# A change to a kernel

A Trainium2 kernel in Tile. Each change is traced through the code before it is run; then its result is given, and at the end why.

## The inputs

From the reference program:

~~~python
D_MODEL = 1024
BATCH = 1
SEQ = 2048
DEPTH = 2
N_A_LAYERS = DEPTH // 2
N_B_LAYERS = DEPTH - N_A_LAYERS
LRU_WIDTH = D_MODEL * 3 // 2
LRU_BLOCKS = 16
LRU_BLOCK_W = LRU_WIDTH // LRU_BLOCKS
CONV_WIDTH = 4
LRU_C = 8.0
N_Q_HEADS = 16
N_KV_HEADS = 2
GROUP = N_Q_HEADS // N_KV_HEADS
HEAD_DIM = 64
ATT_WIDTH = N_Q_HEADS * HEAD_DIM
WINDOW = 128
BLOCK = 128
EPS = 1e-6
kernel_name = "yoco_rglru_swa_sink_alibi_trunk"
_drawn_inputs = setup_inputs
def setup_inputs(seed: int = 0) -> dict:
    key = jax.random.key(seed)
    ks = jax.random.split(key, 20)
    nA, nB, R, D = N_A_LAYERS, N_B_LAYERS, LRU_WIDTH, D_MODEL
    f32 = jnp.float32
    nrm = lambda k, shape, s: jax.random.normal(k, shape, f32) * s
    x = jax.random.normal(ks[0], (BATCH, SEQ, D), f32)
    a_norm_g = 1.0 + nrm(ks[1], (nA, D), 0.02)
    a_w_in = nrm(ks[2], (nA, D, 2 * R), D ** -0.5)
    a_conv_w = nrm(ks[3], (nA, CONV_WIDTH, R), CONV_WIDTH ** -0.5)
    a_conv_b = nrm(ks[4], (nA, R), 0.01)
    a_gate_r_w = nrm(ks[5], (nA, LRU_BLOCKS, LRU_BLOCK_W, LRU_BLOCK_W), LRU_BLOCK_W ** -0.5)
    a_gate_r_b = nrm(ks[6], (nA, R), 0.01)
    a_gate_i_w = nrm(ks[7], (nA, LRU_BLOCKS, LRU_BLOCK_W, LRU_BLOCK_W), LRU_BLOCK_W ** -0.5)
    a_gate_i_b = nrm(ks[8], (nA, R), 0.01)
    a8 = jax.random.uniform(ks[9], (nA, R), f32, 0.9, 0.999)
    a0 = a8 ** (1.0 / LRU_C)
    a_lambda = jnp.log(a0) - jnp.log1p(-a0)
    a_w_out = nrm(ks[10], (nA, R, D), R ** -0.5)
    kv_norm_g = 1.0 + nrm(ks[11], (D,), 0.02)
    w_kv = nrm(ks[12], (D, 2 * N_KV_HEADS * HEAD_DIM), D ** -0.5)
    k_norm_g = 1.0 + nrm(ks[13], (HEAD_DIM,), 0.02)
    b_norm_g = 1.0 + nrm(ks[14], (nB, D), 0.02)
    b_w_in = nrm(ks[15], (nB, D, 2 * ATT_WIDTH), D ** -0.5)
    q_norm_g = 1.0 + nrm(ks[16], (nB, HEAD_DIM), 0.02)
    sinks = nrm(ks[17], (nB, N_Q_HEADS), 0.5)
    b_w_out = nrm(ks[18], (nB, ATT_WIDTH, D), ATT_WIDTH ** -0.5)
    return {"x": x, "a_norm_g": a_norm_g, "a_w_in": a_w_in, "a_conv_w": a_conv_w,
            "a_conv_b": a_conv_b, "a_gate_r_w": a_gate_r_w, "a_gate_r_b": a_gate_r_b,
            "a_gate_i_w": a_gate_i_w, "a_gate_i_b": a_gate_i_b, "a_lambda": a_lambda,
            "a_w_out": a_w_out, "kv_norm_g": kv_norm_g, "w_kv": w_kv, "k_norm_g": k_norm_g,
            "b_norm_g": b_norm_g, "b_w_in": b_w_in, "q_norm_g": q_norm_g, "sinks": sinks,
            "b_w_out": b_w_out}
def setup_inputs(seed=0):
    import zlib
    import numpy as np
    out = dict(_drawn_inputs(seed))
    spreads = {}
    factors = {'a_norm_g': 5.232,
     'a_gate_r_b': 8.0,
     'a_gate_i_b': 8.0,
     'kv_norm_g': 8.0,
     'k_norm_g': 8.0,
     'b_norm_g': 8.0,
     'q_norm_g': 8.0,
     'sinks': 64.0}
    for name, (base, spread) in spreads.items():
        noise = np.random.default_rng([zlib.crc32(name.encode()), seed]).standard_normal(out[name].shape)
        drawn = base * np.exp(spread * noise) if base else spread * noise
        out[name] = __import__('jax').numpy.asarray(drawn.astype(out[name].dtype))
    for name, factor in factors.items():
        out[name] = (out[name] * factor).astype(out[name].dtype)
    return out
~~~

## The kernel

This version passes the check below.

~~~python
import itertools
import math
from contextlib import ExitStack
import numpy as np
import concourse.bass as bass
import concourse.tile as tile
from concourse import mybir
from concourse.masks import make_identity
from concourse._compat import with_exitstack
F32 = mybir.dt.float32
F16 = mybir.dt.float16
BF16 = mybir.dt.bfloat16
I32 = mybir.dt.int32
U32 = mybir.dt.uint32
AF = mybir.ActivationFunctionType
ALU = mybir.AluOpType
AX = mybir.AxisListType
P = 128
S = 2048
D = 1024
R = 1536
NB = S // P
KD = D // P
KR = R // P
CH = 512
NCH = S // CH
NTRI = 4
HEADS = 16
HD = 64
EPS = 1e-6
GCOLS = 576
NEG = -3.0e38
GAP_QK, GAP_SOFT, GAP_PT, NORM_AT, SPLIT_AT = 700.0, 8000.0, 9500.0, 0, 5
RATE = (3, 2, 2, 2)
LN2_15 = 15.0 * math.log(2.0)
DEBUG = ()
@with_exitstack
def trunk(ctx, tc, x, wA, gw, par, gains, woA, wkv, wB, woB, vec, alib, out, dbg=None):
    nc = tc.nc
    dbg = dbg or {}
    act, dve, pool, pe = nc.scalar, nc.vector, nc.gpsimd, nc.tensor
    cp = ctx.enter_context(tc.tile_pool(name="cp", bufs=1))
    wp = ctx.enter_context(tc.tile_pool(name="wp", bufs=1))
    xpool = ExitStack()
    xp = xpool.enter_context(tc.tile_pool(name="xn", bufs=1))
    tmp = [xp]
    dr = ctx.enter_context(tc.tile_pool(name="dr", bufs=1, space=bass.MemoryType.DRAM))
    psA = ExitStack()
    tpb = [2]
    psum = [psA.enter_context(tc.tile_pool(name="psA", bufs=1, space=bass.MemoryType.PSUM))]
    id16 = xp.tile([P, P], F16, name="id16")
    make_identity(nc, id16)
    id32 = xp.tile([P, P], F32, name="id32")
    make_identity(nc, id32)
    ones = cp.tile([P, P], F32, name="ones")
    dve.memset(ones, 1.0)
    mhalf = cp.tile([P, HEADS], F32, name="mhalf")
    dve.memset(mhalf, -0.5)
    gain = xp.tile([P, 3 * KD], F32, name="gain")
    nc.sync.dma_start(gain, gains)
    gabs = xp.tile([P, 3 * KD], F32, name="gabs")
    dve.scalar_tensor_tensor(gabs, gain, -1.0, gain, ALU.mult, ALU.max)
    pr = xp.tile([P, KR, 8], F32, name="pr")
    nc.sync.dma_start(pr, par.rearrange("p (t c) -> p t c", c=8))
    yD = dr.tile([NB, P, KR, P], F32, name="yD")
    x1D = dr.tile([NB, P, D], F32, name="x1D")
    def pst(shape, dt, tag, name, bufs):
        return psum[0].tile(shape, dt, tag=tag, name=name, bufs=bufs)
    cnt = [0]
    def uniq(s):
        cnt[0] += 1
        return f"{s}_{cnt[0]}"
    def floor2(mx, n, keep):
        tp = pst([n, P], F32, "tp", uniq("f2t"), 2)
        pe.transpose(tp, mx, id32)
        m1 = xp.tile([n, 1], F32, tag="f2m", name=uniq("f2m"), bufs=2)
        dve.tensor_reduce(m1, tp, AX.X, ALU.max)
        m2 = xp.tile([n, 1], F32, tag="f2n", name=uniq("f2n"), bufs=2)
        dve.tensor_scalar(m2, m1, 1e-30, None, ALU.max)
        m3 = xp.tile([n, 1], F32, tag="f2o", name=uniq("f2o"), bufs=2)
        dve.tensor_scalar(m3.bitcast(U32), m2.bitcast(U32), 0x7F800000, None, ALU.bitwise_and)
        dg = xp.tile([n, n], F32, tag="f2d", name=uniq("f2d"), bufs=2)
        dve.tensor_scalar(dg, id32[:n, :n], m3, None, ALU.mult)
        bp = pst([P, n], F32, "tp", uniq("f2b"), 2)
        pe.matmul(bp, ones[:n, :], dg, start=True, stop=True)
        dve.tensor_copy(keep, bp)
    def col(name, n=1):
        return tmp[0].tile([P, n], F32, tag=f"{name}{n}", name=uniq(name), bufs=2)
    def mm(o, lhsT, rhs, start, stop):
        pe.matmul(o, lhsT, rhs, start=start, stop=stop, skip_group_check=True)
    cb2 = xp.tile([P, 2], F32, name="cb2")
    cneg = xp.tile([P, KR], F32, name="cneg")
    chalf = xp.tile([P, KR], F32, name="chalf")
    def conv_bounds():
        cabs = xp.tile([P, KR, 5], F32, name="cabs")
        dve.scalar_tensor_tensor(cabs, pr[:, :, 0:5], -1.0, pr[:, :, 0:5], ALU.mult, ALU.max)
        csum = xp.tile([P, KR], F32, name="csum")
        dve.tensor_reduce(csum, cabs[:, :, 0:4], AX.X, ALU.add)
        cmx = xp.tile([P, 2], F32, name="cmx")
        dve.tensor_reduce(cmx[:, 0:1], csum, AX.X, ALU.max)
        dve.tensor_reduce(cmx[:, 1:2], cabs[:, :, 4], AX.X, ALU.max)
        floor2(cmx, 2, cb2)
    def decay():
        nlam = xp.tile([P, KR], F32, name="nlam")
        lamv = pr[:, :, 7]
        dve.tensor_scalar(nlam, lamv, -1.0, None, ALU.mult)
        nal = xp.tile([P, KR], F32, name="nal")
        dve.tensor_tensor(nal, nlam, lamv, ALU.min)
        ee = xp.tile([P, KR], F32, name="ee")
        act.activation(ee, nal, AF.Exp)
        e2 = xp.tile([P, KR], F32, name="e2")
        dve.tensor_scalar(e2, ee, 2.0, None, ALU.add)
        e3 = xp.tile([P, KR], F32, name="e3")
        dve.reciprocal(e3, e2)
        sv = xp.tile([P, KR], F32, name="sv")
        dve.tensor_tensor(sv, ee, e3, ALU.mult)
        s2 = xp.tile([P, KR], F32, name="s2")
        dve.tensor_tensor(s2, sv, sv, ALU.mult)
        hn = xp.tile([P, KR], F32, name="hn")
        dve.tensor_scalar(hn, s2, 1.0 / 17.0, 1.0 / 15.0, ALU.mult, ALU.add)
        for d in (13, 11, 9, 7, 5, 3, 1):
            dve.tensor_tensor(hn, hn, s2, ALU.mult)
            dve.tensor_scalar(hn, hn, 1.0 / d, None, ALU.add)
        dve.tensor_tensor(hn, hn, sv, ALU.mult)
        sp = xp.tile([P, KR], F32, name="sp")
        dve.tensor_scalar(sp, nlam, 0.0, None, ALU.max)
        dve.scalar_tensor_tensor(sp, hn, 2.0, sp, ALU.mult, ALU.add)
        dve.tensor_scalar(cneg, sp, -8.0, None, ALU.mult)
        dve.tensor_scalar(chalf, sp, 4.0, None, ALU.mult)
    def wtile(name):
        return wp.tile([P, 2, 3072], F16, tag="W", name=name, bufs=4)
    def absmax_rows(src, nk, gcol, dest):
        a = col("amx", nk)
        dve.tensor_reduce(a, src, AX.X, ALU.max, apply_absolute_value=True)
        dve.tensor_tensor(a, a, gabs[:, gcol : gcol + nk], ALU.mult)
        dve.tensor_reduce(dest, a, AX.X, ALU.max)
    def row_scales(nk, gcol, inv):
        gs = col("gs", nk)
        dve.tensor_scalar(gs, gain[:, gcol : gcol + nk], inv, 16384.0, ALU.mult, ALU.mult)
        return gs
    def split_flat(src, scale, hi, lo):
        act.activation(hi, src, AF.Copy, scale=scale)
        dve.scalar_tensor_tensor(lo, src, scale, hi, ALU.mult, ALU.subtract)
    def rstd10(ss):
        var = col("var")
        dve.tensor_scalar(var, ss, 1.0 / D, EPS, ALU.mult, ALU.add)
        rs = col("rs")
        pool.tensor_tensor(rs, var, mhalf[:, 0:1], ALU.pow)
        r10 = col("r10")
        dve.tensor_scalar(r10, rs, 1024.0, None, ALU.mult)
        return r10
    def normalize(xb, hi, lo):
        ss = col("ss")
        act.activation(lo.bitcast(BF16), xb, AF.Square, accum_out=ss)
        split_flat(xb, rstd10(ss), hi, lo)
    def transpose_to(parts, dest):
        for w in range(2):
            tp = pst([P, KD, P], F16, "tp", uniq("xt"), tpb[0])
            for k in range(KD):
                pe.transpose(tp[:, k], parts[w][:, k * P : (k + 1) * P], id16)
            if w == 0:
                act.copy(dest[:, w], tp)
            else:
                dve.tensor_copy(dest[:, w], tp)
    def flip(src, dest):
        nc.sync.dma_start_transpose(dest, src)
    def run_side(side, n):
        for _ in range(n):
            if next(side, None) is None:
                return
    def drain(g):
        for _ in g or ():
            pass
    PASSES = ((0, 0), (0, 1), (1, 0))
    p1pool = ExitStack()
    p1 = p1pool.enter_context(tc.tile_pool(name="p1", bufs=1, side="right"))
    ymx = xp.tile([P, NCH, KR], F32, name="ymx")
    xnT = [xp.tile([P, 2 * KD * CH], F16, name=f"xnT{c}") for c in range(NCH)]
    xnV = [t.rearrange("p (w k n) -> p w k n", w=2, k=KD) for t in xnT]
    uhist = xp.tile([P, KR, 3], F32, name="uhist")
    hlast = xp.tile([P, KR], F32, name="hlast")
    def stx(name, shape, dt=F32):
        return p1.tile(shape, dt, tag="st", name=uniq(name), bufs=3)
    def load_x(c, b, dst):
        nc.sync.dma_start(dst, x[c * CH + b * P : c * CH + (b + 1) * P, :])
    def turn_x(c, b, parts):
        transpose_to(parts, xnV[c][:, :, :, b * P : (b + 1) * P])
    def xparts(i):
        if i % 2 == 0:
            t = p1.tile([P, 2, D], F16, tag="xhl", name=uniq("xhl"), bufs=1)
            return t[:, 0], t[:, 1]
        return tuple(p1.tile([P, D], F16, tag=f"ri{w}", name=uniq("xri"), bufs=4) for w in range(2))
    def norm_chunk(c):
        for b in range(CH // P):
            xb = stx("xb", [P, D])
            load_x(c, b, xb)
            yield 1
            t = p1.tile([P, 2, D], F16, tag="xhl", name=uniq("xhl"), bufs=1)
            normalize(xb, t[:, 0], t[:, 1])
            flip(t.rearrange("p w d -> p (w d)"), xnV[c].rearrange("p w k n -> p (w k) n")[:, :, b * P : (b + 1) * P])
            yield 1
    def prep_part(g, part, W):
        st = []
        for h in range(2):
            t = stx("st", [P, 4, 384])
            c0 = part * R + g * 384
            nc.sync.dma_start(
                t, wA[:, c0 : c0 + 384].rearrange("(k p) c -> p k c", p=P)[:, 4 * h : 4 * h + 4]
            )
            st.append(t)
        yield 1
        mx = col("mx", 2)
        for h in range(2):
            absmax_rows(st[h], 4, 4 * h, mx[:, h : h + 1])
            yield 1
        m = col("m")
        dve.tensor_reduce(m, mx, AX.X, ALU.max)
        pw = col("pw%d" % part)
        floor2(m, 1, pw)
        inv = col("inv")
        dve.reciprocal(inv, pw)
        gs = row_scales(KD, 0, inv)
        w = wtile(uniq("w")).rearrange("p a (k c) -> p a k c", k=KD)
        W["w%d" % part], W["p%d" % part] = w, pw
        for k in range(KD):
            split_flat(st[k // 4][:, k % 4], gs[:, k : k + 1], w[:, 0, k], w[:, 1, k])
            if k % 2:
                yield 1
    def prep_gates(g, W):
        st = stx("gst", [P, 2 * GCOLS])
        nc.sync.dma_start(st, gw[g])
        yield 1
        m = col("m")
        dve.tensor_reduce(m, st, AX.X, ALU.max, apply_absolute_value=True)
        yield 1
        pw = col("pwg")
        floor2(m, 1, pw)
        inv = col("inv")
        dve.reciprocal(inv, pw)
        sc = col("gsc")
        dve.tensor_scalar(sc, inv, 16384.0, None, ALU.mult)
        w = p1.tile([P, 2, 2, GCOLS], F16, tag="gw", name=uniq("gw"), bufs=2)
        for i in range(2):
            split_flat(st[:, i * GCOLS : (i + 1) * GCOLS], sc, w[:, 0, i], w[:, 1, i])
            yield 1
        W["gt"], W["pg"] = w, pw
    def scales_x(g, W):
        px = W["p0"]
        b1 = col("b1")
        dve.tensor_scalar(b1, px, cb2[:, 0:1], 4096.0, ALU.mult, ALU.mult)
        b2 = col("b2")
        dve.scalar_tensor_tensor(b2, cb2[:, 1:2], 2.0, b1, ALU.mult, ALU.add)
        pb = col("pb")
        dve.tensor_scalar(pb.bitcast(U32), b2.bitcast(U32), 0x7F800000, None, ALU.bitwise_and)
        ipb = col("ipb")
        dve.reciprocal(ipb, pb)
        cws = col("cws")
        dve.tensor_scalar(cws, ipb, px, 1.0 / 1024.0, ALU.mult, ALU.mult)
        cbs = col("cbs")
        dve.tensor_scalar(cbs, ipb, 16384.0, None, ALU.mult)
        cw = xp.tile([P, 3, 5], F32, tag="cwS", name=uniq("cwS"), bufs=2)
        dve.tensor_scalar(cw[:, :, 0:4], pr[:, 3 * g : 3 * g + 3, 0:4], cws, None, ALU.mult)
        dve.tensor_scalar(cw[:, :, 4:5], pr[:, 3 * g : 3 * g + 3, 4:5], cbs, None, ALU.mult)
        isig = col("isig")
        dve.tensor_scalar(isig, pb, 2.0**-14, None, ALU.mult)
        W["cw"], W["isig"], W["pb"] = cw, isig, pb
    def scales_g(W):
        rsc = col("rsc")
        dve.tensor_scalar(rsc, W["pb"], W["pg"], 2.0**-28, ALU.mult, ALU.mult)
        gsc = col("gsc2")
        dve.tensor_scalar(gsc, W["p1"], 2.0**-24, None, ALU.mult)
        W["rsc"], W["gsc"] = rsc, gsc
    def prep(g, W):
        yield from prep_part(g, 0, W)
        scales_x(g, W)
        yield from prep_part(g, 1, W)
        yield from prep_gates(g, W)
        scales_g(W)
    def proj(w, j, c, name):
        o = pst([P, CH], F32, "mm", name, 6)
        n = 0
        for wi, xi in PASSES:
            for k in range(KD):
                mm(o, w[:, wi, k, j * P : (j + 1) * P], xnV[c][:, xi, k, :], n == 0, n == 3 * KD - 1)
                n += 1
        return o
    def unit(g, c, W, last=False):
        xs, hls, gss = [], [], []
        def inx(j):
            t = 3 * g + j
            o = proj(W["w0"], j, c, uniq("pu"))
            u = p1.tile([P, CH + 3], F32, tag="u", name=uniq("u"), bufs=3)
            act.copy(u[:, 3:], o)
            if c == 0:
                pool.memset(u[:, 0:3], 0.0)
            else:
                pool.tensor_copy(u[:, 0:3], uhist[:, t])
            if c + 1 < NCH:
                pool.tensor_copy(uhist[:, t], u[:, CH : CH + 3])
            xc = p1.tile([P, CH], F32, tag="xc", name=uniq("xc"), bufs=4)
            cw = W["cw"]
            dve.tensor_scalar(xc, u[:, 0:CH], cw[:, j, 0:1], cw[:, j, 4:5], ALU.mult, ALU.add)
            for d in range(1, 4):
                dve.scalar_tensor_tensor(xc, u[:, d : d + CH], cw[:, j, d : d + 1], xc, ALU.mult, ALU.add)
            hl = p1.tile([P, 2, CH], F16, tag="hl", name=uniq("hl"), bufs=4)
            act.copy(hl[:, 0], xc)
            dve.tensor_tensor(hl[:, 1], xc, hl[:, 0], ALU.subtract)
            xs.append(xc)
            hls.append(hl)
        def ing(j):
            o = proj(W["w1"], j, c, uniq("pg"))
            gs = p1.tile([P, CH], F32, tag="gs", name=uniq("gs"), bufs=4)
            act.activation(gs, o, AF.Sigmoid, scale=W["gsc"])
            dve.scalar_tensor_tensor(gs, o, W["gsc"], gs, ALU.mult, ALU.mult)
            gss.append(gs)
        def gate(w):
            gt = W["gt"]
            o = [pst([P, CH], F32, "mm", uniq("pr"), 6) for _ in range(3)]
            for j in range(3):
                for n, (wi, xi) in enumerate(PASSES):
                    mm(o[j], gt[:, wi, w, j * P : (j + 1) * P], hls[j][:, xi], n == 0, False)
            for n, (wi, xi) in enumerate(PASSES):
                mm(o[0][96:128], gt[:, wi, w, 384:416], hls[1][:, xi], False, n == 2)
                mm(o[1][0:64], gt[:, wi, w, 416:480], hls[0][:, xi], False, n == 2)
            for n, (wi, xi) in enumerate(PASSES):
                mm(o[1][64:128], gt[:, wi, w, 480:544], hls[2][:, xi], False, n == 2)
                mm(o[2][0:32], gt[:, wi, w, 544:576], hls[1][:, xi], False, n == 2)
            row = []
            for j in range(3):
                t = 3 * g + j
                v = p1.tile([P, CH], F32, tag=f"ri{w}", name=uniq("ri"), bufs=4)
                act.activation(v, o[j], AF.Sigmoid, bias=pr[:, t, 5 + w : 6 + w], scale=W["rsc"])
                row.append(v)
            return row
        def decayed(ra):
            qs = []
            for j in range(3):
                t = 3 * g + j
                q = p1.tile([P, CH], F32, tag="q", name=uniq("q"), bufs=3)
                act.activation(q, ra[j], AF.Tanh, scale=chalf[:, t : t + 1])
                qs.append(q)
            for j in range(3):
                t = 3 * g + j
                act.activation(ra[j], ra[j], AF.Exp, scale=cneg[:, t : t + 1])
            for j in range(3):
                act.activation(qs[j], qs[j], AF.Sqrt)
            return qs
        def recur(j, a, i, q):
            t = 3 * g + j
            dve.scalar_tensor_tensor(i, xs[j], W["isig"], i, ALU.mult, ALU.mult)
            dve.scalar_tensor_tensor(q, a, 1.0, q, ALU.add, ALU.mult)
            dve.tensor_tensor(i, i, q, ALU.mult)
            h = p1.tile([P, CH], F32, tag="h", name=uniq("h"), bufs=2)
            init = 0.0 if c == 0 else hlast[:, t : t + 1]
            dve.tensor_tensor_scan(h, a, i, init, ALU.mult, ALU.add)
            if c + 1 < NCH:
                pool.tensor_copy(hlast[:, t : t + 1], h[:, CH - 1 : CH])
            return h
        def emit_y(j, h):
            t = 3 * g + j
            gs = gss[j]
            dve.tensor_tensor(gs, h, gs, ALU.mult)
            dve.tensor_reduce(ymx[:, c, t : t + 1], gs, AX.X, ALU.max, apply_absolute_value=True)
            pool.dma_start(
                yD[4 * c : 4 * c + 4, :, t, :].rearrange("b p n -> p b n"),
                gs.rearrange("p (b n) -> p b n", n=P),
            )
        for j in range(3):
            inx(j)
            yield 1
        if not last:
            for j in range(3):
                ing(j)
                yield 1
            r = gate(0)
            i = gate(1)
            q = decayed(r)
            for j in range(3):
                emit_y(j, recur(j, r[j], i[j], q[j]))
        else:
            ing(0)
            yield 1
            r = gate(0)
            i = gate(1)
            q = decayed(r)
            ing(1)
            yield 1
            ing(2)
            yield 1
            for j in range(3):
                emit_y(j, recur(j, r[j], i[j], q[j]))
    W0 = {}
    part0 = prep_part(0, 0, W0)
    xs2 = [wtile(f"xs{i}").rearrange("p a c -> p (a c)").bitcast(F32) for i in range(2)]
    xb0 = [xs2[b // 3][:, (b % 3) * D : (b % 3 + 1) * D] for b in range(6)]
    load_x(0, 0, xb0[0])
    load_x(0, 1, xb0[1])
    next(part0)
    load_x(0, 2, xb0[2])
    load_x(0, 3, xb0[3])
    parts = {}
    for b in range(4):
        parts[b] = xparts(b)
        normalize(xb0[b], *parts[b])
        if b > 0:
            turn_x(0, b - 1, parts[b - 1])
        if b < 2:
            next(part0)
        if b == 1:
            next(part0)
    turn_x(0, 3, parts[3])
    drain(part0)
    conv_bounds()
    scales_x(0, W0)
    def first_side():
        yield from prep_part(0, 1, W0)
        yield from prep_gates(0, W0)
        decay()
        scales_g(W0)
    def side0():
        for c in range(1, NCH):
            yield from norm_chunk(c)
            yield "chunk"
    def w_out_scale():
        omx = xp.tile([P, KR], F32, name="omx")
        for k in range(KR):
            st = stx("wst", [P, D])
            nc.sync.dma_start(st, woA[k * P : (k + 1) * P, :])
            yield 1
            dve.tensor_reduce(omx[:, k : k + 1], st, AX.X, ALU.max, apply_absolute_value=True)
        om = col("m")
        dve.tensor_reduce(om, omx, AX.X, ALU.max)
        yield 1
        floor2(om, 1, pwo)
        iwo = xp.tile([P, 1], F32, name="iwo")
        dve.reciprocal(iwo, pwo)
        dve.tensor_scalar(swo, iwo, 16384.0, None, ALU.mult)
    wo = []
    def w_out_prep(q):
        w = wtile(uniq("wo")).rearrange("p a (k c) -> p a k c", k=3)
        wo.append(w)
        for k in range(3):
            st = stx("wst", [P, D])
            nc.sync.dma_start(st, woA[(3 * q + k) * P : (3 * q + k + 1) * P, :])
            yield 1
            split_flat(st, swo, w[:, 0, k], w[:, 1, k])
    def y_scale(c):
        ym = col("m")
        dve.tensor_reduce(ym, ymx[:, c], AX.X, ALU.max)
        floor2(ym, 1, py[c])
        iy = col("iy")
        dve.reciprocal(iy, py[c])
        dve.tensor_scalar(sy[c], iy, 16384.0, None, ALU.mult)
        dve.tensor_scalar(cA[c], py[c], pwo, 2.0**-28, ALU.mult, ALU.mult)
    pwo = xp.tile([P, 1], F32, name="pwo")
    swo = xp.tile([P, 1], F32, name="swo")
    py, sy, cA = ([xp.tile([P, 1], F32, name=f"{n}{c}") for c in range(NCH)] for n in ("py", "sy", "cA"))
    W = W0
    for g in range(NTRI):
        Wn = {}
        if g == 0:
            side = itertools.chain(first_side(), side0())
        elif g + 1 < NTRI:
            side = prep(g + 1, Wn)
        else:
            side = itertools.chain(w_out_scale(), w_out_prep(0), w_out_prep(1))
        for c in range(NCH):
            last = g == NTRI - 1 and c == NCH - 1
            if last:
                drain(side)
                side = w_out_prep(2)
            if g == 0 and c == NCH - 1:
                side = prep(1, Wn)
            for _ in unit(g, c, W, last):
                run_side(side, RATE[g] if not (g == 0 and c == 0) else 5)
            if g == 0 and c + 1 < NCH:
                while next(side, "chunk") != "chunk":
                    pass
            if g == NTRI - 1 and not last and c > 0:
                y_scale(c - 1)
        drain(side)
        W = Wn
    y_scale(NCH - 2)
    drain(w_out_prep(3))
    y_scale(NCH - 1)
    p1pool.close()
    bw = ctx.enter_context(tc.tile_pool(name="bw", bufs=1, side="right", reuse_waits="tile"))
    wq = [bw.tile([P, 2, 2, 2 * D], F16, name=f"wq{i}") for i in range(4)]
    wk = bw.tile([P, 2, KD, 256], F16, name="wk")
    vecs = bw.tile([P, 144], F32, name="vecs")
    xT = [bw.tile([P, 2 * KD, P], F16, name=f"xT{i}") for i in range(2)]
    nc.sync.dma_start(vecs, vec)
    pB = {k: bw.tile([P, 1], F32, name=f"pw_{k}") for k in ("kv", "q", "g", "o")}
    swb = bw.tile([P, 1], F32, name="swb")
    def out_block(b):
        c = b // 4
        base = xnT[b % 3].bitcast(F32)
        yb = base[:, 0 : KR * P]
        nc.sync.dma_start(yb, yD[b].rearrange("p t n -> p (t n)"))
        xb = base[:, KR * P : KR * P + D]
        nc.sync.dma_start(xb, x[b * P : (b + 1) * P, :])
        h0 = 2 * (KR * P + D)
        yh = [xnT[b % 3][:, h0 + i * KR * P : h0 + (i + 1) * KR * P] for i in range(2)]
        split_flat(yb, sy[c], *yh)
        o = [pst([P, CH], F32, "mm", uniq("po"), 6) for _ in range(2)]
        for lo, hi in ((0, 9), (9, KR)):
            for n in range(2):
                i = 0
                for t in range(lo, hi):
                    for yi, wi in PASSES:
                        mm(
                            o[n],
                            yh[yi][:, t * P : (t + 1) * P],
                            wo[t // 3][:, wi, t % 3, n * CH : (n + 1) * CH],
                            t == 0 and yi == 0 and wi == 0,
                            t == KR - 1 and wi == 1,
                        )
                yield 1
        for n in range(2):
            xs_ = xb[:, n * CH : (n + 1) * CH]
            dve.scalar_tensor_tensor(xs_, o[n], cA[c], xs_, ALU.mult, ALU.add)
        pool.dma_start(x1D[b], xb)
    stg = [0]
    def bstage(n):
        stg[0] += 1
        return xnT[3].bitcast(F32)[:, (stg[0] % 2) * 2048 : (stg[0] % 2) * 2048 + n]
    def prep_rows(load, pieces, nk, gcol, key):
        mx = col("bmx", pieces)
        for i in range(pieces):
            st = load(i)[0]
            yield 1
            absmax_rows(st, nk, gcol + i * nk, mx[:, i : i + 1])
            yield 1
        m = col("m")
        dve.tensor_reduce(m, mx, AX.X, ALU.max)
        yield 1
        pw = pB[key]
        floor2(m, 1, pw)
        inv = col("inv")
        dve.reciprocal(inv, pw)
        for i in range(pieces):
            st, hi, lo = load(i)
            yield 1
            gs = row_scales(nk, gcol + i * nk, inv)
            for k in range(nk):
                split_flat(st[:, k], gs[:, k : k + 1], hi[:, k], lo[:, k])
                yield 1
    def load_kv(i):
        st = bstage(KD * 256).rearrange("p (k c) -> p k c", k=KD)
        nc.sync.dma_start(st, wkv.rearrange("(k p) c -> p k c", p=P))
        return st, wk[:, 0], wk[:, 1]
    def load_wB(half):
        def f(i):
            st = bstage(2 * D).rearrange("p (k c) -> p k c", k=2)
            nc.sync.dma_start(
                st, wB[2 * i * P : (2 * i + 2) * P, half * D : (half + 1) * D].rearrange("(k p) c -> p k c", p=P)
            )
            v = wq[i][:, :, :, half * D : (half + 1) * D]
            return st, v[:, 0], v[:, 1]
        return f
    def w_outB_scale():
        omb = col("omb", 4)
        for i in range(4):
            st = bstage(2 * D)
            nc.sync.dma_start(
                st.rearrange("p (k c) -> p k c", k=2),
                woB[2 * i * P : (2 * i + 2) * P, :].rearrange("(k p) c -> p k c", p=P),
            )
            yield 1
            dve.tensor_reduce(omb[:, i : i + 1], st, AX.X, ALU.max, apply_absolute_value=True)
        m = col("m")
        dve.tensor_reduce(m, omb, AX.X, ALU.max)
        yield 1
        floor2(m, 1, pB["o"])
        iwb = col("inv")
        dve.reciprocal(iwb, pB["o"])
        dve.tensor_scalar(swb, iwb, 16384.0, None, ALU.mult)
    side = itertools.chain(
        prep_rows(load_kv, 1, KD, KD, "kv"),
        prep_rows(load_wB(0), 4, 2, 2 * KD, "q"),
        prep_rows(load_wB(1), 4, 2, 2 * KD, "g"),
        w_outB_scale(),
    )
    for b in range(NB):
        for _ in out_block(b):
            run_side(side, 2 if b else 0)
        if b == NB - 3:
            drain(side)
            fx = xnT[3].bitcast(F32)[:, 0:D]
            nc.sync.dma_start(fx, x1D[0])
            fh = xnT[3][:, 2 * D : 4 * D]
            normalize(fx, fh[:, 0:D], fh[:, D : 2 * D])
            flip(fh, xT[0])
    xpool.close()
    psA.close()
    psum[0] = ctx.enter_context(tc.tile_pool(name="psB", bufs=1, space=bass.MemoryType.PSUM, reuse_waits="tile"))
    p3 = ctx.enter_context(tc.tile_pool(name="p3", bufs=1, reuse_waits="tile"))
    tmp[0] = p3
    wob = [wtile(uniq("wob")).rearrange("p a b -> p (a b)") for _ in range(3)]
    yhl = wob[2][:, 4 * D : 6 * D]
    ppx = wtile("ppx").rearrange("p a b -> p (a b)")
    xhl = ppx[:, 0 : 2 * D]
    pT = ppx[:, 2 * D : 4 * D].rearrange("p (w h n) -> p w h n", w=2, h=8)
    pU = ppx[:, 4 * D : 6 * D].rearrange("p (w h n) -> p w h n", w=2, h=8)
    def orow(wi, k):
        i = 3 * wi + k % 3 if k < 6 else 2 * wi + k - 6
        return wob[k // 3][:, i * D : (i + 1) * D]
    def prep_out():
        for k in range(KD):
            stw = p3.tile([P, D], F32, tag="f4", name=uniq("wst"), bufs=2)
            nc.sync.dma_start(stw, woB[k * P : (k + 1) * P, :])
            split_flat(stw, swb, orow(0, k), orow(1, k))
    gg = p3.tile([P, HD], F32, name="gg")
    dve.scalar_tensor_tensor(gg, vecs[:, 0:64], 0.125, vecs[:, 64:128], ALU.mult, ALU.mult)
    ggm = p3.tile([P, 1], F32, name="ggm")
    dve.tensor_reduce(ggm, gg, AX.X, ALU.max, apply_absolute_value=True)
    dve.tensor_scalar(ggm, ggm, 2.0**-20, None, ALU.max)
    pgg = p3.tile([P, 1], F32, name="pgg")
    dve.tensor_scalar(pgg.bitcast(U32), ggm.bitcast(U32), 0x7F800000, None, ALU.bitwise_and)
    igg = p3.tile([P, 1], F32, name="igg")
    dve.reciprocal(igg, pgg)
    gk = p3.tile([P, HD], F32, name="gk")
    dve.tensor_scalar(gk, gg, igg, 2048.0, ALU.mult, ALU.mult)
    qsc = p3.tile([P, HEADS], F32, name="qsc")
    ssc = p3.tile([P, HEADS], F32, name="ssc")
    for h in range(0, HEADS, 2):
        pool.memset(qsc[:, h : h + 2], 2.0 ** (4 + h // 2))
        pool.memset(ssc[:, h : h + 2], 2.0 ** -(15 + h // 2))
    dve.tensor_scalar(ssc, ssc, pgg, None, ALU.mult)
    iss = p3.tile([P, 1], F32, name="iss")
    dve.tensor_scalar(iss, igg, 2.0**15, None, ALU.mult)
    al = p3.tile([P, 2 * P], F32, name="al")
    nc.sync.dma_start(al, alib)
    dve.tensor_scalar(al, al, iss, None, ALU.mult)
    negt = p3.tile([P, P], F32, name="negt")
    pool.affine_select(negt, ones, [[1, P]], ALU.is_gt, 0.0, base=0, channel_multiplier=-1)
    mask = p3.tile([P, P], I32, name="mask")
    dve.tensor_copy(mask, negt)
    dve.tensor_scalar(negt, negt, NEG, None, ALU.mult)
    def eps_of(key, name):
        i = p3.tile([P, 1], F32, name=name + "i")
        dve.reciprocal(i, pB[key])
        e = p3.tile([P, 1], F32, name=name)
        dve.tensor_scalar(i, i, 2.0**24, None, ALU.mult)
        dve.tensor_tensor(e, i, i, ALU.mult)
        dve.tensor_scalar(e, e, EPS, None, ALU.mult)
        return e
    epsk = eps_of("kv", "epsk")
    epsq = eps_of("q", "epsq")
    gscB = p3.tile([P, 1], F32, name="gscB")
    dve.tensor_scalar(gscB, pB["g"], 2.0**-24, None, ALU.mult)
    cB = p3.tile([P, 1], F32, name="cB")
    dve.tensor_scalar(cB, pB["o"], pB["kv"], 2.0**-31, ALU.mult, ALU.mult)
    st = [dict() for _ in range(NB)]
    def proj3(o, xt, w, n0, n1):
        i = 0
        for xi, wi in PASSES:
            for k in range(KD):
                mm(o, xt[:, xi * KD + k, :], w(wi, k)[:, n0:n1], i == 0, i == 3 * KD - 1)
                i += 1
                if i % 4 == 0:
                    yield 4 * (n1 - n0) / 2.4
    def qrow(wi, k):
        return wq[k // 2][:, wi, k % 2, :]
    def kvrow(wi, k):
        return wk[:, wi, k, :]
    def fetch(b):
        xb = p3.tile([P, D], F32, tag="x1", name=uniq("x1"), bufs=4)
        nc.sync.dma_start(xb, x1D[b])
        st[b]["x1"] = xb
    def norm(b):
        normalize(st[b]["x1"], xhl[:, 0:D], xhl[:, D : 2 * D])
        flip(xhl, xT[b % 2])
    def project(b):
        d = st[b]
        xt = xT[b % 2]
        kv = pst([P, 256], F32, "mm", uniq("pkv"), 3)
        yield from proj3(kv, xt, kvrow, 0, 256)
        kn = p3.tile([P, 2, HD], F32, tag="kn", name=uniq("kn"), bufs=1)
        kss = col("kss", 2)
        for h in range(2):
            act.activation(kn[:, h], kv[:, h * 64 : h * 64 + 64], AF.Square, accum_out=kss[:, h : h + 1])
        kva = col("kva", 2)
        dve.tensor_scalar(kva, kss, 1.0 / HD, epsk, ALU.mult, ALU.add)
        rk = col("rk", 2)
        pool.tensor_tensor(rk, kva, mhalf[:, 0:2], ALU.pow)
        kd = p3.tile([P, 2, 2, 2, HD], F16, tag="kd", name=uniq("kd"), bufs=1)
        for h in range(2):
            dve.scalar_tensor_tensor(kn[:, h], kv[:, h * 64 : h * 64 + 64], rk[:, h : h + 1], gk, ALU.mult, ALU.mult)
        for r in range(2):
            act.copy(kd[:, :, 0, r], kn)
        for r in range(2):
            pool.tensor_tensor(kd[:, :, 1, r], kn, kd[:, :, 0, 0], ALU.subtract)
        kt = p3.tile([P, 2, 2, 2, P], F16, tag="kT", name=uniq("kT"), bufs=2)
        flip(
            kd.rearrange("p h w r d -> p (h w r d)"), kt.rearrange("p h w r n -> p (h w) r n")[:, :, 1, :]
        )
        if b == 0:
            pool.memset(kt[:, :, :, 0, :], 0.0)
        else:
            pool.tensor_copy(kt[:, :, :, 0, :], st[b - 1]["kT"][:, :, :, 1, :])
        d["kT"] = kt
        v32 = p3.tile([P, 2, HD], F32, tag="v32", name=uniq("v32"), bufs=2)
        act.activation(v32, kv[:, 128:256].rearrange("p (h d) -> p h d", h=2), AF.Copy, scale=2.0**-21)
        vt = p3.tile([P, 2, 2, 2, HD], F16, tag="vt", name=uniq("vt"), bufs=2)
        act.copy(vt[:, 0, :, 0], v32)
        pool.tensor_tensor(vt[:, 0, :, 1], v32, vt[:, 0, :, 0], ALU.subtract)
        vd = p3.tile([P, 2, HD], F32, tag="vd", name=uniq("vd"), bufs=1)
        if b == 0:
            pool.tensor_scalar(vd, v32, -1.0, None, ALU.mult)
        else:
            pool.tensor_tensor(vd, st[b - 1]["v32"], v32, ALU.subtract)
        act.copy(vt[:, 1, :, 0], vd)
        pool.tensor_tensor(vt[:, 1, :, 1], vd, vt[:, 1, :, 0], ALU.subtract)
        d["v32"], d["vt"] = v32, vt
        qn = p3.tile([P, HEADS, HD], F32, tag="f4", name=uniq("qn"), bufs=2)
        qh = p3.tile([P, HEADS, 2, HD], F16, tag="qh", name=uniq("qh"), bufs=1)
        sq = qh.rearrange("p h r d -> p (h r d)").bitcast(F32)
        qss = col("qss", HEADS)
        for n in range(2):
            o = pst([P, CH], F32, "mm", uniq("pq"), 3)
            yield from proj3(o, xt, qrow, n * CH, n * CH + CH)
            sl = qn[:, 8 * n : 8 * n + 8].rearrange("p h d -> p (h d)")
            act.activation(sq[:, n * CH : n * CH + CH], o, AF.Square)
            act.copy(sl, o)
        dve.tensor_reduce(qss, sq.rearrange("p (h d) -> p h d", d=HD), AX.X, ALU.add)
        qva = col("qva", HEADS)
        dve.tensor_scalar(qva, qss, 1.0 / HD, epsq, ALU.mult, ALU.add)
        rq = col("rq", HEADS)
        pool.tensor_tensor(rq, qva, mhalf, ALU.pow)
        rq2 = col("rq2", HEADS)
        pool.tensor_tensor(rq2, rq, qsc, ALU.mult)
        pool.tensor_tensor(qn, qn, rq2.unsqueeze(2).to_broadcast([P, HEADS, HD]), ALU.mult)
        d["qn"], d["qh"] = qn, qh
    def split_q(b):
        d = st[b]
        qn, qh = d["qn"], d["qh"]
        act.copy(qh[:, :, 0], qn)
        dve.tensor_tensor(qh[:, :, 1], qn, qh[:, :, 0], ALU.subtract)
        qT = p3.tile([P, HEADS, P], F16, tag="qT", name=uniq("qT"), bufs=1)
        flip(qh.rearrange("p h r d -> p (h r d)"), qT)
        d["qT"] = qT
    def project_gate(b):
        d = st[b]
        xt = xT[b % 2]
        gs = p3.tile([P, D], F32, tag="gs", name=uniq("gs"), bufs=2)
        for n in range(2):
            o = pst([P, CH], F32, "mm", uniq("pg"), 3)
            yield from proj3(o, xt, qrow, D + n * CH, D + n * CH + CH)
            sl = gs[:, n * CH : n * CH + CH]
            act.activation(sl, o, AF.Sigmoid, scale=gscB)
            dve.scalar_tensor_tensor(sl, o, gscB, sl, ALU.mult, ALU.mult)
        d["gs"] = gs
    def attend(b):
        d = st[b]
        qT, kt, vt, gs = d["qT"], d["kT"], d["vt"], d["gs"]
        s = p3.tile([P, HEADS, P], F32, tag="s", name=uniq("s"), bufs=1)
        rl = col("rl", HEADS)
        lsum = col("lsum", HEADS)
        mr = col("mr", HEADS)
        mt = col("mt", HEADS)
        bi = col("bi", HEADS)
        sk = col("sk", HEADS)
        gv = gs.rearrange("p (h d) -> p h d", d=HD)
        def soft(n):
            hs = slice(8 * n, 8 * n + 8)
            dve.tensor_tensor(mt[:, hs], mr[:, hs], ssc[:, hs], ALU.mult)
            dve.tensor_tensor(mt[:, hs], mt[:, hs], vecs[:, 128 + 8 * n : 136 + 8 * n], ALU.max)
            dve.tensor_scalar(bi[:, hs], mt[:, hs], -1.0, LN2_15, ALU.mult, ALU.add)
            for h in range(8 * n, 8 * n + 8):
                dve.tensor_scalar(s[:, h], s[:, h], ssc[:, h : h + 1], bi[:, h : h + 1], ALU.mult, ALU.add)
            act.activation(s[:, hs], s[:, hs], AF.Exp)
            dve.tensor_tensor(sk[:, hs], vecs[:, 128 + 8 * n : 136 + 8 * n], bi[:, hs], ALU.add)
            act.activation(sk[:, hs], sk[:, hs], AF.Exp)
        def norms(n):
            hs = slice(8 * n, 8 * n + 8)
            dve.tensor_reduce(lsum[:, hs], s[:, hs], AX.X, ALU.add)
            dve.tensor_tensor(lsum[:, hs], lsum[:, hs], sk[:, hs], ALU.add)
            dve.reciprocal(rl[:, hs], lsum[:, hs])
        def scale_gate(n):
            hs = slice(8 * n, 8 * n + 8)
            pool.tensor_tensor(gv[:, hs], gv[:, hs], rl[:, hs].unsqueeze(2).to_broadcast([P, 8, HD]), ALU.mult)
        def cut(n):
            hs = slice(8 * n, 8 * n + 8)
            ph = p3.tile([P, 2, 8, P], F16, tag="ph", name=uniq("ph"), bufs=2)
            dve.tensor_copy(ph[:, 0], s[:, hs])
            dve.tensor_tensor(ph[:, 1], s[:, hs], ph[:, 0], ALU.subtract)
            return ph
        def turn(n, ph):
            flip(ph.rearrange("p w h n -> p (w h n)"), pT.rearrange("p w h n -> p (w h) n"))
            for w in range(2):
                pool.affine_select(
                    pU[:, w], pT[:, w], [[0, 8], [-1, P]], ALU.is_gt, 0.0, base=0, channel_multiplier=1
                )
        def weigh(n, y):
            for q4 in range(2):
                o = pst([P, 4, 2, HD], F32, "po", uniq("po"), 2)
                for i in range(4):
                    h = 4 * q4 + i
                    of = o[:, i].rearrange("p a d -> p (a d)")
                    mm(of, pT[:, 0, h], vt[:, 0, n].rearrange("p a d -> p (a d)"), True, False)
                    mm(of, pU[:, 0, h], vt[:, 1, n].rearrange("p a d -> p (a d)"), False, False)
                    mm(o[:, i, 0], pT[:, 1, h], vt[:, 0, n, 0], False, False)
                    mm(o[:, i, 0], pU[:, 1, h], vt[:, 1, n, 0], False, True)
                c0 = n * CH + q4 * 256
                yv = y[:, c0 : c0 + 256].rearrange("p (h d) -> p h d", d=HD)
                act.copy(yv, o[:, :, 1])
                dve.tensor_tensor(yv, yv, o[:, :, 0], ALU.add)
                if q4 == 0:
                    yield 800
        for hp in range(8):
            o = pst([P, 2, 2 * P], F32, "s", uniq("s"), 3)
            for i in range(2):
                h = 2 * hp + i
                for w in range(2):
                    mm(o[:, i], qT[:, h], kt[:, h // 8, w].rearrange("p r n -> p (r n)"), w == 0, w == 1)
            sl = s[:, 2 * hp : 2 * hp + 2]
            act.copy(sl, o[:, :, P:])
            dve.copy_predicated(sl, mask.unsqueeze(1).to_broadcast([P, 2, P]), o[:, :, 0:P])
            if b == 0:
                dve.tensor_tensor(sl, sl, negt.unsqueeze(1).to_broadcast([P, 2, P]), ALU.add)
            for i in range(2):
                h = 2 * hp + i
                dve.tensor_tensor_reduce(
                    s[:, h], s[:, h], al[:, i * P : (i + 1) * P], 1.0, -3.4e38, ALU.add, ALU.max, mr[:, h : h + 1]
                )
            yield GAP_QK
            if hp == 3:
                soft(0)
                turn(0, cut(0))
                norms(0)
                scale_gate(0)
        soft(1)
        c1 = cut(1)
        norms(1)
        yield GAP_SOFT
        y = p3.tile([P, D], F32, tag="f4", name=uniq("y"), bufs=2)
        yield from weigh(0, y)
        turn(1, c1)
        scale_gate(1)
        yield GAP_PT
        yield from weigh(1, y)
        dve.tensor_tensor(y, y, gs, ALU.mult)
        ya = col("ya")
        dve.tensor_reduce(ya, y, AX.X, ALU.max, apply_absolute_value=True)
        dve.tensor_scalar(ya, ya, 1e-30, None, ALU.max)
        pyb = col("pyb")
        dve.tensor_scalar(pyb.bitcast(U32), ya.bitcast(U32), 0x7F800000, None, ALU.bitwise_and)
        iyb = col("iyb")
        dve.reciprocal(iyb, pyb)
        syb = col("syb")
        dve.tensor_scalar(syb, iyb, 16384.0, None, ALU.mult)
        co = col("co")
        dve.tensor_tensor(co, pyb, cB, ALU.mult)
        split_flat(y, syb, yhl[:, 0:D], yhl[:, D : 2 * D])
        d["co"] = co
        yT = p3.tile([P, 2 * KD, P], F16, tag="yT", name=uniq("yT"), bufs=1)
        flip(yhl, yT)
        d["yT"] = yT
    def finish(b):
        d = st[b]
        yT = d["yT"]
        for n in range(2):
            o = pst([P, CH], F32, "mm", uniq("pf"), 3)
            yield from proj3(o, yT, orow, n * CH, n * CH + CH)
            sl = d["x1"][:, n * CH : n * CH + CH]
            dve.scalar_tensor_tensor(sl, o, d["co"], sl, ALU.mult, ALU.add)
        pool.dma_start(out[b * P : (b + 1) * P, :], d["x1"])
    def between(b):
        if b + 3 < NB:
            fetch(b + 3)
        if b + 1 < NB:
            yield from project(b + 1)
        f = finish(b - 1) if b > 0 else iter(())
        for i, t in enumerate(f):
            if i == SPLIT_AT and b + 1 < NB:
                split_q(b + 1)
            yield t
        pg = project_gate(b + 1) if b + 1 < NB else iter(())
        for i, t in enumerate(pg):
            if i == SPLIT_AT and b == 0:
                split_q(1)
            if i == NORM_AT:
                norm(b + 2) if b + 2 < NB else None
            yield t
    def weave(main, fill):
        debt = 0.0
        for gap in main:
            debt += gap
            while fill is not None and debt > 0:
                t = next(fill, None)
                if t is None:
                    fill = None
                else:
                    debt -= t
        drain(fill)
    fetch(0)
    fetch(1)
    fetch(2)
    norm(1)
    drain(project(0))
    for i, t in enumerate(project_gate(0)):
        if i == SPLIT_AT:
            split_q(0)
    prep_out()
    for b in range(NB):
        weave(attend(b), between(b))
    drain(finish(NB - 1))
_OUTS = [((S, D), "float32")]
def _layout(inputs):
    f = lambda n: np.ascontiguousarray(np.asarray(inputs[n]), dtype=np.float32)
    wr, wi = f("a_gate_r_w")[0], f("a_gate_i_w")[0]
    gw = np.zeros((NTRI, P, 2, GCOLS), np.float32)
    for g in range(NTRI):
        for i, w in enumerate((wr, wi)):
            b = w[4 * g : 4 * g + 4]
            o = gw[g, :, i]
            o[0:96, 0:96] = b[0]
            o[96:128, 96:128] = b[1][0:32, 0:32]
            o[0:64, 128:192] = b[1][32:96, 32:96]
            o[64:128, 192:256] = b[2][0:64, 0:64]
            o[0:32, 256:288] = b[2][64:96, 64:96]
            o[32:128, 288:384] = b[3]
            o[0:64, 384:416] = b[1][32:96, 0:32]
            o[96:128, 416:480] = b[1][0:32, 32:96]
            o[0:32, 480:544] = b[2][64:96, 0:64]
            o[64:128, 544:576] = b[2][0:64, 64:96]
    par = np.zeros((P, KR, 8), np.float32)
    par[:, :, 0:4] = f("a_conv_w")[0].reshape(4, KR, P).transpose(2, 1, 0)
    for c, n in ((4, "a_conv_b"), (5, "a_gate_r_b"), (6, "a_gate_i_b"), (7, "a_lambda")):
        par[:, :, c] = f(n)[0].reshape(KR, P).T
    gains = np.concatenate(
        [g.reshape(KD, P).T for g in (f("a_norm_g")[0], f("kv_norm_g"), f("b_norm_g")[0])], axis=1
    )
    vec = np.broadcast_to(
        np.concatenate([f("q_norm_g")[0], f("k_norm_g"), f("sinks")[0]])[None, :], (P, 144)
    )
    slopes = np.exp2(-8.0 * np.arange(1, HEADS + 1, dtype=np.float32) / HEADS).astype(np.float32)
    q, j = np.arange(P)[:, None], np.arange(P)[None, :]
    dist = np.where(j <= q, q - j, q - j + P).astype(np.float32)
    alib = -slopes[None, :2, None] * dist[:, None, :]
    return {
        "x": f("x")[0],
        "wA": f("a_w_in")[0],
        "gw": gw.reshape(NTRI, P, 2 * GCOLS),
        "par": par.reshape(P, KR * 8),
        "gains": gains,
        "woA": f("a_w_out")[0],
        "wkv": f("w_kv"),
        "wB": f("b_w_in")[0],
        "woB": f("b_w_out")[0],
        "vec": vec,
        "alib": alib.reshape(P, 2 * P).astype(np.float32),
    }
def kernel(**inputs):
    import concourse.bacc as _bacc
    from concourse.bass_utils import run_bass_kernel_spmd as _run
    nc = _bacc.Bacc("TRN2", target_bir_lowering=False, num_devices=1)
    arrays, args = {}, []
    for name, a in _layout(inputs).items():
        a = np.ascontiguousarray(a)
        arrays[f"in_{name}_dram"] = a
        args.append(
            nc.dram_tensor(f"in_{name}_dram", a.shape, mybir.dt.from_np(a.dtype), kind="ExternalInput").ap()
        )
    for i, (shape, dtype) in enumerate(_OUTS):
        dt = mybir.dt.from_np(np.dtype(dtype))
        args.append(nc.dram_tensor(f"out_{i}_dram", shape, dt, kind="ExternalOutput").ap())
    with tile.TileContext(nc) as tc:
        trunk(tc, *args)
    r = _run(nc, [arrays], core_ids=[0])
    return r.results[0]["out_0_dram"].reshape(1, S, D)
~~~

## The check

Each version is built for the chip and then run in the instruction-level simulator with its race detector on. The run must end, and the outputs must be finite and agree with the reference within bounds. A version can fail by a data race, a semaphore race, a deadlock, NaN or inf, wrong values, a read of memory that it has not written, or a refusal by the build. The simulator fills memory that was never written with NaN and refuses most reads of bytes that still belong to an earlier tile. Tile gives a tile its slot at its first write; tiles of one tag take their slots in the order in which the code first writes them, while other ready work may be reordered; a deadlock over slots is found when the kernel is built.

## Change 1, to the kernel above

~~~diff
--- before.py
+++ after.py
@@ -605,11 +605,10 @@
     def orow(wi, k):
         i = 3 * wi + k % 3 if k < 6 else 2 * wi + k - 6
         return wob[k // 3][:, i * D : (i + 1) * D]
-    def prep_out():
-        for k in range(KD):
-            stw = p3.tile([P, D], F32, tag="f4", name=uniq("wst"), bufs=2)
-            nc.sync.dma_start(stw, woB[k * P : (k + 1) * P, :])
-            split_flat(stw, swb, orow(0, k), orow(1, k))
+    def prep_out(k):
+        stw = p3.tile([P, D], F32, tag="f4", name=uniq("wst"), bufs=2)
+        nc.sync.dma_start(stw, woB[k * P : (k + 1) * P, :])
+        split_flat(stw, swb, orow(0, k), orow(1, k))
     gg = p3.tile([P, HD], F32, name="gg")
     dve.scalar_tensor_tensor(gg, vecs[:, 0:64], 0.125, vecs[:, 64:128], ALU.mult, ALU.mult)
     ggm = p3.tile([P, 1], F32, name="ggm")
@@ -753,7 +752,7 @@
         d["gs"] = gs
     def attend(b):
         d = st[b]
-        qT, kt, vt, gs = d["qT"], d["kT"], d["vt"], d["gs"]
+        qT, kt, vt = d["qT"], d["kT"], d["vt"]
         s = p3.tile([P, HEADS, P], F32, tag="s", name=uniq("s"), bufs=1)
         rl = col("rl", HEADS)
         lsum = col("lsum", HEADS)
@@ -761,7 +760,6 @@
         mt = col("mt", HEADS)
         bi = col("bi", HEADS)
         sk = col("sk", HEADS)
-        gv = gs.rearrange("p (h d) -> p h d", d=HD)
         def soft(n):
             hs = slice(8 * n, 8 * n + 8)
             dve.tensor_tensor(mt[:, hs], mr[:, hs], ssc[:, hs], ALU.mult)
@@ -779,6 +777,7 @@
             dve.reciprocal(rl[:, hs], lsum[:, hs])
         def scale_gate(n):
             hs = slice(8 * n, 8 * n + 8)
+            gv = d["gs"].rearrange("p (h d) -> p h d", d=HD)
             pool.tensor_tensor(gv[:, hs], gv[:, hs], rl[:, hs].unsqueeze(2).to_broadcast([P, 8, HD]), ALU.mult)
         def cut(n):
             hs = slice(8 * n, 8 * n + 8)
@@ -829,18 +828,18 @@
                 soft(0)
                 turn(0, cut(0))
                 norms(0)
-                scale_gate(0)
         soft(1)
         c1 = cut(1)
         norms(1)
         yield GAP_SOFT
+        scale_gate(0)
         y = p3.tile([P, D], F32, tag="f4", name=uniq("y"), bufs=2)
         yield from weigh(0, y)
         turn(1, c1)
         scale_gate(1)
         yield GAP_PT
         yield from weigh(1, y)
-        dve.tensor_tensor(y, y, gs, ALU.mult)
+        dve.tensor_tensor(y, y, d["gs"], ALU.mult)
         ya = col("ya")
         dve.tensor_reduce(ya, y, AX.X, ALU.max, apply_absolute_value=True)
         dve.tensor_scalar(ya, ya, 1e-30, None, ALU.max)
@@ -869,20 +868,24 @@
     def between(b):
         if b + 3 < NB:
             fetch(b + 3)
-        if b + 1 < NB:
+        if 0 < b and b + 1 < NB:
             yield from project(b + 1)
-        f = finish(b - 1) if b > 0 else iter(())
-        for i, t in enumerate(f):
-            if i == SPLIT_AT and b + 1 < NB:
-                split_q(b + 1)
-            yield t
-        pg = project_gate(b + 1) if b + 1 < NB else iter(())
-        for i, t in enumerate(pg):
-            if i == SPLIT_AT and b == 0:
-                split_q(1)
-            if i == NORM_AT:
-                norm(b + 2) if b + 2 < NB else None
-            yield t
+        if b > 0:
+            if b == NB - 1:
+                yield from project_gate(b)
+            for i, t in enumerate(finish(b - 1)):
+                if i == SPLIT_AT and b + 1 < NB:
+                    split_q(b + 1)
+                yield t
+        if b + 2 < NB:
+            for i, t in enumerate(project_gate(b + 1)):
+                if i == NORM_AT:
+                    norm(b + 2)
+                if b == 0 and i == SPLIT_AT:
+                    split_q(1)
+                yield t
+                if b == 0 and i < KD:
+                    prep_out(i)
     def weave(main, fill):
         debt = 0.0
         for gap in main:
@@ -902,7 +905,7 @@
     for i, t in enumerate(project_gate(0)):
         if i == SPLIT_AT:
             split_q(0)
-    prep_out()
+    drain(project(1))
     for b in range(NB):
         weave(attend(b), between(b))
     drain(finish(NB - 1))
~~~

### Trace

1. The diff, in order:
 - `prep_out(k)` handles one row block: a `stw` tile (tag `f4`, 2 slots) and `orow(0, k)`, `orow(1, k)` in `wob`.
 - `attend` drops its early `gs` and `gv`; `scale_gate` looks up `d["gs"]` when called.
 - `scale_gate(0)` moves from after `hp == 3` to after `yield GAP_SOFT`; the final multiply reads `d["gs"]`.
 - `between`: `project(b + 1)` only for `0 < b`; the gate of block 15 moves into `between(15)`; `prep_out(i)` goes inside `project_gate(1)`, where `split_q(1)` already was.
 - Before the loop, `drain(project(1))` replaces `prep_out()`.

2. Costs, for later use. `proj3` issues 24 matmuls and yields 6 times. At width 512 each yield is 2048/2.4 = 853.3, and at width 256 it is 426.7. So `project` costs 2560 + 10240 = 12800, while `project_gate` and `finish` cost 10240 each over 12 yields. `attend` pays 8 × 700 = 5600, then 8000, 800, 9500 and 800: 24700 in all.

3. Is `d["gs"]` present whenever `scale_gate(0)` runs? Block 0 gets it before the loop. Blocks 1 to 14 get it from `between(0)` to `between(13)`, since `b + 2 < NB` holds up to b=13, and `weave` drains the rest. Block 15: `between(14)` runs `project(15)` and `finish(13)` only; `between(15)` starts with `project_gate(15)`. After the eight QK gaps 7 yields are used (5973). After GAP_SOFT the total is 13600, so all 12 yields are taken at 10240, and with 3360 left the thirteenth `next` executes `d["gs"] = gs` and enters `finish(14)`. Only then does `attend(15)` resume and call `scale_gate(0)`. The key exists and both halves of the tile are already written in code order, so the RAW dependency is tracked.

4. Does a moved scale change a value? `weigh` does not read `gs`. `rl[:, 0:8]` comes from `norms(0)`, earlier. Each half is scaled once, before `y * gs`. The value is the same.

5. Are the `xT` contents right? `norm(b + 2)` writes `xT[b % 2]` at gate item 0. At b=0 it writes `xT[0]`, whose readers `project(0)` and `project_gate(0)` are earlier; `project(1)` and gate 1 read `xT[1]`, filled by `norm(1)`. At b=7 it writes `xT[1]` for block 9, with gate 7 finished in `between(6)` and gate 8 on `xT[0]`. At b=13, `norm(15)` fills `xT[1]`. At b=14 and 15 nothing is normalized, so the late gate 15 still reads block 15.

6. `project(1)` ahead of `attend(0)`: `kT`, `vt` and `v32` have 2 slots each, holding blocks 0 and 1. `project(2)`, in `between(1)`, takes those of block 0, last read in `attend(0)` or `project(1)`. `qh` has one slot: block 1 first writes it as `sq` after `split_q(0)` flipped block 0. `kd`, `kn` and `vd` live only within one `project`.

7. Tag `qT` has one slot. When does `split_q(1)` land in `attend(0)`? Yields consumed after k gaps are ceil(700k/853.3): 5 at k=5, 5 at k=6, 6 at k=7. The sixth item is i=5, so `split_q(1)` is traced after hp=6, and hp=7 still reads `qT` of block 0. The flip into the new `qT` is a first write and must wait for the old tile's release, which covers the hp=7 matmuls. Can hp=7 wait on the flip? Its inputs are old `qT`, `kt` of block 0 and an `s` PSUM slot freed by the ACT copy and DVE predicated copy of hp=4. None touches the new `qT`. The gate matmuls before it need `mm` banks freed by ACT and DVE, again not by the flip. The flip's own inputs, `qh` high and low, need no new slot. No cycle, and no overwrite, because the slot is not granted early. Later blocks call `split_q` after 12800, beyond 5600.

8. Tag `f4`, 2 slots, first writes in order: `qn`(0), `qn`(1), `stw` 0 to 7, `y`(0), `qn`(2), `y`(1). `qn`(1) stays live until `split_q(1)`, while `stw` 0 to 4 come earlier in the code. If they reuse the free slot, each follows the last one's two readers. If one needs the slot of `qn`(1), that waits for the ACT copy and DVE subtract of `split_q(1)`; these write the already placed `qh` and depend on no `stw`, and they are ready work that may go ahead of a blocked split. No cycle in either case. All eight `prep_out` calls are traced by the ninth `next`, before GAP_SOFT's 13600 is spent, so `y`(0) comes after them. From b=1 on, `y(b)` and `qn(b+1)` take the two slots.

9. Are all `wob` rows written before `finish(0)`? k runs 0 to 7 as i < 8 of 12 items, all in `between(0)`; `finish(0)` is in `between(1)`. `wob[0]`, `wob[1]`, `wob[2]` and `ppx` take the four `W` slots. In `wob[2]` rows 6 and 7 occupy columns 0 to 4D, and `yhl` 4D to 6D, so they are disjoint. `swb` was computed by the drained side work.

10. `yT` has one slot. `finish(14)` ends at 20480 in `between(15)`, below 24700, so it is traced before `yT`(15) is written. In middle trips `finish` ends at 12800 + 10240 = 23040, also below. `finish(13)` in `between(14)` is the same, and `split_q(15)` fires at its item 5.

11. `gs` has 2 slots: `gs`(15) takes that of `gs`(13), read out in `attend(13)`. `x1`: `fetch(3)` takes the fourth slot; the later fetches keep their places and reuse the tile of `finish(b - 1)`. No new operand kind, engine or PSUM tag appears; PSUM remains 3 + 3 + 2 banks, and SBUF does not grow.

12. Weighing: the riskiest access is the `qT` flip of block 1 ahead of hp=7; the slot release over all accessors closes it, and hp=7 needs nothing from the flip. Next is `d["gs"]` of block 15, closed by 10240 < 13600. The `f4` overlap leaves a small doubt about slots. The forecast is that the version passes.

Verdict before the run: it passes the check (chance of passing: 87 in 100).

### Result

The version passed the check.

## Why change 1 passed

A near version read memory that it had not written, or went out of bounds:

~~~text
RuntimeError: Attempt to read data for sbuf tensor wob_1060_7466 (id: 849) accessed memory that's potentially conflicting with
  - wo_956_5897 (line 131, id: 774)
~~~

From that version to this one:

~~~diff
--- before.py
+++ after.py
@@ -885,6 +885,6 @@
                     split_q(1)
                 yield t
-                if b == 0 and i % 2 == 0:
-                    prep_out(i // 2) if i < 2 * KD else None
+                if b == 0 and i < KD:
+                    prep_out(i)
     def weave(main, fill):
         debt = 0.0
~~~

The easiest thing to break is the set of output-weight rows that `finish(0)` reads. `prep_out(k)` now runs only while `project_gate(1)` is stepped, and that generator yields 12 times: two calls of `proj3`, each with 24 matmuls and a yield every fourth. The lines `if b == 0 and i < KD:` and `prep_out(i)` give k = 0 to 7, one per item, all inside `between(0)`. `finish(0)` is in `between(1)`, so every row is written first.

The near version called `prep_out(i // 2)` for even i only. With i from 0 to 11 that gives k = 0 to 5, and the guard `i < 2 * KD` is never false. Rows 6 and 7, columns 0 to 4D of `wob[2]`, stay unwritten, although the tile has its slot through `yhl`. Those bytes still belong to an earlier `wo` tile of tag `W`. The message names that pair, `wob_1060_7466` against `wo_956_5897`. The reader is likely a matmul of `finish(0)` through `orow`. The deciding rule, that the simulator refuses most reads of bytes that still belong to an earlier tile, comes from the stated check and the message; the count comes from the code.

The trace in hindsight. The forecast was right, and step 9 decided it: "k runs 0 to 7 as i < 8 of 12 items", with rows 6 and 7 in columns 0 to 4D of `wob[2]`. The late lookup of `d["gs"]` for block 15 holds, since 10240 < 13600. Steps 7 and 8 rested on how Tile releases slots and lets ready work pass a blocked first write. The pass settles that this build finds no cycle over `qT` or `f4` and that the simulator accepts the accesses; it settles nothing about the chip.

To carry over. When one-off preparation is spread over the yields of another generator, count those yields and list the indices the guard really reaches, then compare them with every row the first consumer reads.
